# A change to a kernel

A Trainium2 kernel in Tile. Each change is traced through the code before it is run; then its result is given, and at the end why.

## The inputs

From the reference program:

~~~python
D_MODEL = 1024
BATCH = 1
SEQ = 256
DEPTH = 2
DEC_BATCH = 8
DEC_SEQ = 1
PAST_LEN = 1024
PAGE_SIZE = 128
N_A_LAYERS = DEPTH // 2
N_B_LAYERS = DEPTH - N_A_LAYERS
SSM_GROUP = 16
N_SSM_GROUPS = D_MODEL // SSM_GROUP
SSM_STATE = 64
DT_MIN = 1e-3
DT_MAX = 1e-1
DIL_WINDOWS = (128, 512, 2048)
DIL_RATES = (1, 4, 16)
N_DIL = 3
HEADS_PER_GROUP = 8
HEAD_DIM = 64
ATTN_WIDTH = HEADS_PER_GROUP * HEAD_DIM
D_FF = 2816
EPS = 1e-6
NEG = -1e30
kernel_name = 'yoco_s5_dilated_alibi_macaron'
~~~

The reference program's inputs, by name, type and shape:

~~~text
x_prompt: float32 [1, 256, 1024]
x_sample: float32 [8, 1, 1024]
state_ssm_re: float32 [1, 8, 64, 64]
state_ssm_im: float32 [1, 8, 64, 64]
cache_kv_w128: float32 [8, 128, 2, 8, 64]
cache_kv_w512: float32 [8, 512, 2, 8, 64]
cache_kv_w2048: float32 [8, 1024, 2, 8, 64]
norm_ffn1: float32 [2, 1024]
ffn1_w_in: float32 [2, 1024, 5632]
ffn1_w_out: float32 [2, 2816, 1024]
norm_mix: float32 [2, 1024]
norm_ffn2: float32 [2, 1024]
ffn2_w_in: float32 [2, 1024, 5632]
ffn2_w_out: float32 [2, 2816, 1024]
norm_kv: float32 [1024]
norm_final: float32 [1024]
ssm_log_dt: float32 [1, 64]
ssm_lambda_re: float32 [1, 64, 64]
ssm_lambda_im: float32 [1, 64, 64]
ssm_b_re: float32 [1, 64, 64, 16]
ssm_b_im: float32 [1, 64, 64, 16]
ssm_c_re: float32 [1, 64, 16, 64]
ssm_c_im: float32 [1, 64, 16, 64]
ssm_d: float32 [1, 64, 16]
glu_w: float32 [1, 1024, 2048]
glu_b: float32 [1, 2048]
attn_w_q: float32 [1, 1024, 1536]
attn_w_kv: float32 [1024, 3072]
attn_w_o: float32 [1, 512, 1024]
~~~

## The kernel

This version passes the check below. Parts that the changes do not touch are left out, as marked.

~~~python
import contextlib
import math
import numpy as np
import concourse.bass as bass
from concourse import mybir
F32 = mybir.dt.float32
F32R = mybir.dt.float32r
I32 = mybir.dt.int32
AF = mybir.ActivationFunctionType
ALU = mybir.AluOpType
AX = mybir.AxisListType
PSUM = bass.MemoryType.PSUM
P = 128
KC = 8
NPR = 256
NS = 8
N = NPR + NS
HC = 22
# ... lines 19 to 48 stand in the diff
MIRROR_STEPS = 3
LAG_STEPS = 4
PARAM_STEPS = 8
WARM0, WARM1 = 12, 6
NBLK = 4 * (2 * HC * KC + HC * KC) + 16 * KC + 12 * KC + 24 * KC + 8 * 4
def weight_plan():
    plan = []
# ... lines 56 to 70 left out
    for kind, j in KVQ:
        for g in range(3):
            c = 4 * g + j if kind == "q" else 8 * g + (4 if kind == "v" else 0) + j
            plan.append(("attn_w_q" if kind == "q" else "attn_w_kv", 0, [(k, c) for k in range(KC)]))
# ... lines 75 to 78 left out
class Program:
    def __init__(self, tc, I, O):
        self.tc, self.nc, self.I, self.O = tc, tc.nc, I, O
# ... lines 82 to 95 left out
    def name(self, s):
        self.uid += 1
        return f"{s}_{self.uid}"
    def T(self, pool, shape, tag, dt=F32, bufs=1):
        return pool.tile(list(shape), dt, tag=tag, name=self.name(tag), bufs=bufs)
    def bank(self, tag):
        pool, n = self.ps[tag]
        return pool.tile([P, 512], F32, tag=tag, bufs=n, name=self.name(tag))
# ... lines 104 to 107 left out
    def ts(self, out, a, s1, op0, s2=None, op1=None, eng=None):
        e = eng or self.nc.vector
        if op1 is None:
            e.tensor_scalar(out=out, in0=a, scalar1=s1, scalar2=None, op0=op0)
        else:
            e.tensor_scalar(out=out, in0=a, scalar1=s1, scalar2=s2, op0=op0, op1=op1)
    def stt(self, out, a, s, b, op0, op1):
        self.nc.vector.scalar_tensor_tensor(out=out, in0=a, scalar=s, in1=b, op0=op0, op1=op1)
    def tt(self, out, a, b, op, eng=None):
        (eng or self.nc.vector).tensor_tensor(out=out, in0=a, in1=b, op=op)
    def mul(self, out, a, b, eng=None):
        self.tt(out, a, b, ALU.mult, eng)
    def add(self, out, a, b, eng=None):
        self.tt(out, a, b, ALU.add, eng)
    def sub(self, out, a, b, eng=None):
        self.tt(out, a, b, ALU.subtract, eng)
# ... lines 124 to 133 left out
    def high(self):
# ... lines 135 to 138 left out
        if self.plan[n][0] == "attn_w_o":
            x = self.T(self.kv, [P, 2, 1024], "vc", F32R, bufs=4)
            hi, lo = x[:, 0], x[:, 1]
        else:
            hi = self.T(self.wp, [P, 1024], "whi", F32R, bufs=3)
            lo = self.T(self.wp, [P, 1024], "wlo", F32R, bufs=3)
        self.nc.scalar.copy(hi[:, :m], self.raws[n][:, :m])
        self.conv.append([(hi[:, i:i + P], lo[:, i:i + P]) for i in range(0, m, P)])
        self.todo.append((lo[:, :m], self.raws[n][:, :m], hi.bitcast(F32)[:, :m]))
    def low(self, n=None):
        while self.todo and (n is None or n > 0):
            self.sub(*self.todo.pop(0), eng=self.nc.gpsimd if self.lows in self.pool_lows else None)
# ... lines 151 to 166 left out
    def block(self, name, layer, c, acts, k0=0, tag="mm"):
        w = self.slab(name, layer, [(k0 + k, c) for k in range(len(acts))])
        pt = self.bank(tag)
        for k, a in enumerate(acts):
            self.mm3(pt[:, :N], w[k], a, k == 0, k == len(acts) - 1)
        self.high()
        return pt
    def pair(self, specs, acts, tag="mm", between=None, at=0):
        n = len(acts)
        mm = self.nc.tensor.matmul
        ws = [self.slab(name, layer, [(k0 + k, c) for k in range(n)], i) for i, (name, layer, c, k0) in enumerate(specs)]
        pts = [self.bank(tag)[:, :N] for _ in specs]
        for pt, w in zip(pts, ws):
# ... lines 180 to 182 left out
        for pt, w in zip(pts, ws):
# ... lines 184 to 188 left out
            self.high()
# ... lines 190 to 194 left out
    def split(self, pool, tag, src, scale=None, mid=None):
        nc = self.nc
        hi = self.T(pool, [P, N], tag + "h", F32R)
        lo = self.T(pool, [P, N], tag + "l", F32R)
# ... lines 199 to 242 left out
        pt = self.bank("aux")
# ... lines 244 to 252 left out
    def parts(self):
        ss, sq = self.ss
        hi = self.T(self.wk, [P, N], "t1", F32R, bufs=2)
        lo = self.T(self.wk, [P, N], "t2", F32R, bufs=2)
# ... lines 257 to 266 left out
    def hg(self, c, which, tag="hg"):
        g = self.gains[:, which, c:c + 1]
        return self.split(self.act, f"{tag}{c}", self.h[c], g)
    def ffn(self, which, layer, hg, post, norm, filler=iter(()), hurry=False):
# ... lines 271 to 273 left out
        for third, (a, b) in enumerate(THIRDS):
            hid = []
            for i in range(a, b):
                t1 = self.T(self.wk, [P, N], "t1", bufs=2) if r is not None else None
                if i == 0:
# ... lines 279 to 289 left out
                    t1 = self.T(self.wk, [P, N], "t1", bufs=2)
# ... lines 291 to 326 left out
    def build(self):
        tc, nc, I = self.tc, self.nc, self.I
# ... lines 329 to 331 left out
            tc.tile_pool(name="weights", bufs=1) as self.wp,
# ... lines 333 to 336 left out
        ):
# ... lines 338 to 348 left out
            self.ident = self.cp.tile([P, P], F32, name="ident")
            with tc.tile_pool(name="s5", bufs=1) as self.s5:
# ... lines 351 to 366 left out
                hg = []
# ... lines 368 to 374 left out
                def add(a, b):
                    self.add(sq[a], sq[a], sq[b])
# ... lines 377 to 408 left out
                hg = self.s5_mixer(self.banks(some, "ps1", aux=1))
# ... lines 410 to 412 left out
            with tc.tile_pool(name="kvp", bufs=1) as self.kv:
# ... lines 414 to 431 left out
                hg, nxt2 = nxt, []
# ... lines 433 to 437 left out
                hg = self.attention(nxt2, kvt)
# ... lines 439 to 450 left out
    def s5_load(self):
        nc, I, s5 = self.nc, self.I, self.s5
# ... lines 453 to 456 left out
        self.s0 = s5.tile([P, 2, GP, NS], F32, name="s0")
# ... lines 458 to 481 left out
        self.ts(c, c, 1.0, ALU.add, eng=e)
# ... lines 483 to 490 left out
        self.ts(k, k, 12582912.0, ALU.add, eng=e)
# ... lines 492 to 504 left out
    def s5_build(self):
        nc, I, s5 = self.nc, self.I, self.s5
# ... lines 507 to 549 left out
        bank = self.bank("auxq")
# ... lines 551 to 564 left out
        self.ts(self.glub, self.glub, 0.5, ALU.mult, eng=pg)
        fetch(0, "br", "bc")
        for _ in range(PARAM_STEPS):
            yield
        for q in range(4):
            for k in range(4):
                nc.scalar.copy(qr[32 * (3 - k):32 * (3 - k) + 32, :, q], qn[32 * q:32 * q + 32, :, k])
            if q % 2:
                yield
        e = [u, [sm("e") for _ in range(2)]]
        tp = [sm("tp") for _ in range(2)]
# ... lines 576 to 585 left out
        def rotation():
            e_, m = e, 1
            while m < 32:
                n = min(GP, 256 // m)
                for g in range(0, GP, n):
                    gs = slice(g, g + n)
                    big = [self.T(s5, [P, 256], f"P{j}", bufs=1) for j in range(2)]
                    eb = [e_[0][j][:, gs, None].to_broadcast([P, n, m]) for j in range(2)]
# ... lines 594 to 602 left out
            self.ts(rot[1][:, :, 0], e_[0][1], -1.0, ALU.mult, eng=pg)
        rots = rotation()
        ni = self.T(s5, [P, 4, 4, 32], "A", bufs=1)
# ... lines 606 to 608 left out
        hv = ((slice(0, 64), slice(0, 16)), (slice(64, 128), slice(16, 32)))
        spare = self.inj[0][:, 28:32].rearrange("p (o g) q -> p o (g q)", o=2)
        place = {}
        def matrices(c):
            bbz, g0 = bbz2[c % 2], g02[c % 2]
            gs = slice(4 * c, 4 * c + 4)
            br, bc = src["br"], src["bc"]
            tn = [bank[:, 256:].rearrange("p (a b c) -> p a b c", a=4, b=4), self.T(s5, [P, 4, 4, 16], "D1", bufs=1)]
            qb = [qr[:, j, :, gs, None].to_broadcast([P, 4, 4, 16]) for j in range(2)]
            pg.memset(self.Tm[:, gs], 0.0)
            for o, op in enumerate((ALU.subtract, ALU.add)):
                self.mul(tn[0], br[:, o], qb[0])
                self.mul(tn[1], br[:, 1 - o], qb[1])
                nv = ni.rearrange("p g b t -> p b g t")
                for k in range(2):
                    bs = slice(2 * k, 2 * k + 2)
# ... lines 625 to 629 left out
            cr, ci = (bc[:, k, :, None, :].to_broadcast([P, 4, 4, 16]) for k in (2, 3))
            pr, pi, npi = (z[:, gs, 1:5, None].to_broadcast([P, 4, 4, 16]) for z in (ap[0], ap[1], nap))
            for o, (y0, y1) in enumerate(((pr, pi), (npi, pr))):
# ... lines 633 to 638 left out
                self.sub(out, tg[0], tg[1], pg)
# ... lines 640 to 645 left out
            cb = [self.ccs[:, j, None, gs, None].to_broadcast([P, 2, 4, 16]) for j in range(2)]
            for j in range(2):
                self.mul(tb[j], bc[:, 0:2], cb[j], pg)
            for ps_, cs in hv:
                self.sub(bbz[0][ps_, :, cs], tb[0][ps_, 0], tb[1][ps_, 1], pg)
                self.add(bbz[1][ps_, :, cs], tb[0][ps_, 1], tb[1][ps_, 0], pg)
                nc.scalar.copy(g0[0][ps_, :, cs], bc[ps_, 2])
                nc.scalar.mul(g0[1][ps_, :, cs], bc[ps_, 3], -1.0)
# ... lines 654 to 656 left out
        def lags(c):
            bbz, g0 = bbz2[c % 2], g02[c % 2]
            gs = slice(4 * c, 4 * c + 4)
            for o in range(2):
                x = place.pop((c, o))
                for ps_, cs in hv:
                    nc.scalar.copy(self.G[o][ps_, gs, :, cs], x[ps_])
            for _ in range(LAG_STEPS):
                yield
            kp = self.bank("aux")
            for part in range(2):
                for o in range(2):
                    for j in range(4):
# ... lines 670 to 674 left out
                        nc.tensor.matmul(out, bbz[o][:, j], rhs, start=(o == 0), stop=(o == 1),
                                         tile_position=(0, 32 * j))
# ... lines 677 to 681 left out
            for j in range(4):
                for s in range(4):
                    nc.scalar.copy(self.Tm[32 * s:32 * s + 32, c * 4 + j, s:4], ks[32 * j:32 * j + 32, 0:4 - s])
# ... lines 685 to 690 left out
        def spread():
            going = []
            for n in range(5 * KC + LAG_STEPS + 5):
# ... lines 694 to 704 left out
                if n in (5 * KC + 1, 5 * KC + 2):
                    clear(("A", "br")[n - 5 * KC - 1])
                yield
        yield from spread()
        for _ in rots:
# ... lines 710 to 712 left out
        for _ in range(MIRROR_STEPS):
            yield
        nc.scalar.copy(rot[0][:, :, 1:32], rot[0][:, :, 63:32:-1])
        yield
        nc.scalar.mul(rot[1][:, :, 1:32], rot[1][:, :, 63:32:-1], -1.0)
    def s5_up(self, c):
        nc = self.nc
        h, g = self.h[c], self.gains[:, 1, c:c + 1]
# ... lines 721 to 728 stand in the diff
        for j in range(4):
            for s in range(4):
                nc.tensor.matmul(pt[32 * s:32 * s + 32, j * 80:j * 80 + 80], self.ident[:, 32 * j:32 * j + 32],
                                 up[:, s], start=True, stop=True, tile_position=(0, 32 * s))
    def s5_scale(self, c, rr):
        u = self.ur[c] = self.T(self.act, [P, 4, 80], f"hg{c}h")
        self.mul(u, self.selb.pop(c)[:, :320].rearrange("p (a b) -> p a b", b=80),
                 rr[:, None, :].to_broadcast([P, 4, 80]))
    def s5_mixer(self, pool):
        nc, wk, s5 = self.nc, self.wk, self.s5
        pg = nc.gpsimd
        self.selb = {}
        for c in range(4):
            self.s5_sel(c, "mm" if c else "aux")
# ... lines 743 to 750 stand in the diff
                for i, z in enumerate(self.ss):
                    nc.tensor.matmul(out, self.ones.bitcast(F32)[:, 0:32], cols(z, s), start=(i == 0), stop=(i == 1),
                                     tile_position=(0, 32 * s))
        for c in range(4, 8):
            self.s5_up(c)
        self.s5_sel(4, "mm")
# ... lines 757 to 759 left out
        acc, glu, hg = [], [], []
# ... lines 761 to 764 left out
        big = [self.T(s5, [P, GP // 2, NS], f"D{j}", bufs=1) for j in range(2)]
        pg.tensor_copy(big[0][:, 0, 0:1], rr[:, 0:1])
        for gs in (slice(0, 16), slice(16, 32)):
            ab = [self.ap[j][:, gs, 1, None].to_broadcast([P, GP // 2, NS]) for j in range(2)]
            self.cmul([self.fins[:, j, gs] for j in range(2)], [self.s0[:, j, gs] for j in range(2)], ab, big, pg)
        xs = [z[:, 0:8].rearrange("p g q -> p (g q)")[:, :592].rearrange("p (o g m) -> p o g m", o=2, g=4)
# ... lines 771 to 779 left out
        wide = lambda z, gs, n=64: z[:, None, gs].to_broadcast([P, 2, 4, n])
        def stage_m(c):
            gs = slice(4 * c, 4 * c + 4)
            tmp = zb["t"] = self.T(s5, [P, 2, 4, 64], "A")
# ... lines 784 to 791 left out
        def decay(c):
            gs = slice(4 * c, 4 * c + 4)
            nc.scalar.copy(dec[:, :, 1:], self.mag4[:, gs, None].to_broadcast([P, 4, 63]))
        def stage_s(c):
            tmp = zb["t"]
            self.add(wb[:, 0], wb[:, 0], tmp[:, 1])
            self.sub(wb[:, 1], wb[:, 1], tmp[:, 0])
            z = zb[c] = self.T(s5, [P, 2, 4, 64], "br")
            flat = lambda x: x.rearrange("p a b -> p (a b)")
            for o in range(2):
                nc.vector.tensor_tensor_scan(out=flat(z[:, o]), data0=flat(dec), data1=flat(wb[:, o]), initial=0.0,
                                             op0=ALU.mult, op1=ALU.add)
            if c < KC - 1:
                decay(c + 1)
        def stage_x(c):
            z = zb.pop(c)
            gs = slice(4 * c, 4 * c + 4)
            x = xs[c % 2]
# ... lines 810 to 815 left out
            nc.scalar.copy(x[:, :, :, 0:8], self.s0[:, :, gs])
            xv = x[:, :, :, 9:73]
            self.mul(xv, z, wide(rot[0], gs), e)
# ... lines 819 to 824 left out
            self.sub(xv[:, 0], xv[:, 0], q[1], e)
            self.add(xv[:, 1], xv[:, 1], q[0], e)
        def last(c):
            nc.scalar.copy(self.fin[:, :, 4 * c:4 * c + 4], xs[c % 2][:, :, :, 72])
        def stage_y(c):
            x, u = xs[c % 2], self.ur[c]
            yp = self.bank("aux")
            for s in range(4):
                c0 = 0 if s == 0 else 8
                d0 = 0 if s == 0 else 8 + 64 * s
                for k in range(3):
                    for j in range(4):
# ... lines 837 to 841 left out
                        nc.tensor.matmul(yp[32 * j:32 * j + 32, d0:72 + 64 * s], w, a,
                                         start=(k == 0), stop=(k == 2), tile_position=(0, 32 * j))
            y = yp[:, :N]
            nc.scalar.activation(y, y, AF.Gelu_apprx_tanh)
            hi, lo = (self.T(self.act, [P, N], f"hid{c}{z}", F32R) for z in "hl")
            nc.scalar.copy(hi, y)
            return y, hi, lo
        def stage_g(c, i):
            if i == 0:
                if c == 0:
                    glu.extend(self.bank("mm") for _ in range(2 * NB))
# ... lines 853 to 856 left out
            if i == 2 * NB - 1 and c % 2:
                self.high()
        def gate(o, pv, pz):
            t1 = self.T(wk, [P, N], "t1", bufs=2)
            t2 = self.T(wk, [P, N], "t2", bufs=2)
            nc.scalar.activation(t2, pz[:, :N], AF.Tanh, bias=self.glub[:, 8 + o:9 + o], scale=0.5)
            nc.scalar.activation(t1, pv[:, :N], AF.Identity, bias=self.glub[:, o:o + 1], scale=0.5)
# ... lines 864 to 872 stand in the diff
                self.low()
            self.flush()
        decay(0)
        for _ in range(WARM1):
            nc.tensor.matmul(vb[:, 0, :P], self.ones.bitcast(F32), self.ones.bitcast(F32), start=True, stop=True)
        self.s5_scale(0, rr)
# ... lines 879 to 883 left out
        for t in range(KC + 2):
# ... lines 885 to 894 left out
            if t >= 2:
                y, hi, lo = parts.pop(t - 2)
                self.sub(lo, y, hi.bitcast(F32))
                acc.append((hi, lo))
# ... lines 899 to 908 left out
        nc.sync.dma_start(self.O["sp"], self.fin)
        nc.sync.dma_start(self.O["ss"], self.fins)
# ... lines 911 to 913 left out
        p2 = [self.bank("aux")]
# ... lines 915 to 919 left out
        self.high()
        self.mm3(p2[0][:, :N], w[7], acc[7], False, True)
        t1 = gate(1, glu[2], glu[3])
        self.high()
        out(0, *t0)
        p2.append(self.block(*specs(2)[1], acc))
        out(1, *t1)
        out(2, *gate(2, *p2))
        for o in range(3, KC):
            ps = [self.block(*s, acc) for s in specs(o)]
            self.low(1)
            out(o, *gate(o, *ps))
# ... lines 932 to 938 stand in the diff
        self.dmask = kv.tile([P, 8, 64], F32, name="dmask")
        nc.sync.dma_start(self.dmask, I["dmask"])
        self.sel = kv.tile([P, 4], F32, name="sel")
        nc.sync.dma_start(self.sel, I["sel"])
        self.SS = [kv.tile([P, 323], F32, name=f"SS{q}") for q in range(2)]
        self.vs = kv.tile([P, 4, 3, NS], F32, name="vs")
        self.pn = kv.tile([P, 4, 3, NS], F32, name="pn")
        self.pr = kv.tile([P, 2, 3, 4], F32, name="pr")
# ... lines 947 to 949 left out
        self.load_k(0)
        self.v2 = None
        for q in range(2):
            for i in range(3):
                if q == 0 or i != 1:
                    self.load_v(q, i)
    def fetch(self, n):
        for _ in range(min(n, len(self.loads))):
            self.loads.pop(0)()
    def load_k(self, j):
        def load(q, g):
            t = self.T(self.kv, [P, 4, NKEY[g]], f"kc{g}", bufs=2)
# ... lines 962 to 966 left out
    def load_v(self, q, i):
        def load(b):
            if b == 0:
                if i < 2 or q == 0:
                    v = self.T(self.kv, [P, 4, 512], "vc", bufs=4)
# ... lines 972 to 977 left out
    def kvq(self, kind, g, j, acts, t, mid):
        nc, kv = self.nc, self.kv
        if kind == "q":
            pt = self.block("attn_w_q", 0, 4 * g + j, acts)
            x = self.T(self.act, [P, N], f"hid{4 + g}{'hl'[j % 2]}")
            self.stt(x, pt[:, :N], 0.125, self.rq, ALU.mult, ALU.mult)
            t[kind, g] = x
            mid()
            self.low()
# ... lines 987 to 1012 stand in the diff
        nc.gpsimd.memset(qb, 0.0)
# ... lines 1014 to 1023 stand in the diff
        for g, c0 in enumerate((0, 194, 129)):
            kc = self.kc.pop((j, q, g))
            for b in range(4):
                nc.tensor.matmul(pt[32 * b:32 * b + 32, c0:c0 + NKEY[g]], t["qb"][:, g, 4 * q + b], kc[:, b],
                                 start=True, stop=True, tile_position=(0, 32 * b))
        self.add(self.SS[q], self.sbias if j == 0 else self.SS[q], pt[:, :323])
    def exps(self, *ss):
        nc, kv = self.nc, self.kv
        ms = [self.T(kv, [P, 1], "m", bufs=4) for _ in ss]
        ls = [self.T(kv, [P, 1], "l", bufs=4) for _ in ss]
        for s, m, l in zip(ss, ms, ls):
            nc.vector.tensor_reduce(out=m, in_=s, axis=AX.X, op=ALU.max, negate=True)
            nc.scalar.activation(s, s, AF.Exp, bias=m, accum_out=l)
        return ls
    def scale(self, ss, ls):
# ... lines 1039 to 1101 stand in the diff
        self.sl = self.exps(*self.SS)
    def sample_norms(self):
        self.scale(self.SS, self.sl)
    def sample_turn(self, q):
        nc = self.nc
        z = self.bank("aux")
        ps_ = slice(64 * q, 64 * q + 64)
        for i, (c0, n) in enumerate(self.TILES):
            if i == 2:
                c0, n = c0 - 64 * q, n + 64 * q
            nc.tensor.transpose(z[:n, i * P:(i + 1) * P], self.SS[q][:, c0:c0 + n], self.ident)
        pT = self.T(self.kv, [P, 384], "spT", bufs=2)
        nc.scalar.copy(pT[:, 0:256], z[:, 0:256])
        nc.scalar.copy(pT[ps_, 256:384], z[ps_, 256:384])
        self.spT[q] = pT
    def sample_new(self):
        nc = self.nc
        for q in range(2):
            for g, c in enumerate(self.NEW):
                self.ts(self.pr[:, q, g], self.sel, self.SS[q][:, c:c + 1], ALU.mult)
        z = self.bank("aux")
# ... lines 1123 to 1126 left out
        for q in range(2):
            nc.scalar.copy(self.pn[:, :, :, 4 * q:4 * q + 4], zv[:, :, q].rearrange("p j (g b) -> p j g b", g=3))
    def sample_values(self, q):
        nc, kv = self.nc, self.kv
        o = self.bank("aux")
        for i, (c0, n) in enumerate(self.TILES):
            r0 = 64 * q if i == 2 else 0
            for b in range(4):
                nc.tensor.matmul(o[32 * b:32 * b + 32, :],
                                 self.spT[q][r0:r0 + n, i * P + 32 * b:i * P + 32 * b + 32], self.vc[q, i][:, b],
                                 start=(i == 0), stop=(i == 2), tile_position=(r0, 32 * b))
        om = self.om[q] = self.T(kv, [P, 4, NKEY[0]], "kc0", bufs=2).rearrange(
            "p a b -> p (a b)")[:, :512].rearrange("p (a b) -> p a b", b=64)
        self.mul(om, o.rearrange("p (a b) -> p a b", b=64), self.dmask)
    def sample_out(self, *js):
        nc, kv = self.nc, self.kv
        if js[0] == 0:
            z = self.bank("aux")
            zv = z[:, :32].rearrange("p (j b) -> p j b", b=NS)
# ... lines 1146 to 1148 left out
                                     self.om[q][:, 2 * j:2 * j + 2].rearrange("p a b -> p (a b)"),
                                     self.sel, start=True, stop=True)
            self.mo = self.T(kv, [P, 4, NS], "mo")
            nc.scalar.copy(self.mo, zv)
        a = slice(js[0], js[-1] + 1)
        self.mul(self.pn[:, a], self.pn[:, a], self.vs[:, a])
        for g in range(3):
# ... lines 1156 to 1163 stand in the diff
                   for j in range(4)]
        self.om, self.spT = {}, {}
        self.parts()
        t = [{} for _ in range(4)]
        parts = list(PARTS)
        def due(n):
            while parts and parts[0][0] <= n:
                part, *a = parts.pop(0)[1:]
                if part in ("scores", "probs", "norms", "turn", "tokens", "values", "sample_q", "sample_scores"):
# ... lines 1173 to 1175 left out
        for kind, j in KVQ:
            for g in range(3):
                self.kvq(kind, g, j, hq if kind == "q" else hkv, t[j], lambda: due(n + 0.5))
# ... lines 1179 to 1181 left out
            if (kind, j) == ("k", 0):
                self.rq = self.norm("r")
        hg = []
        ws, pts = [], []
        for o in range(WO):
# ... lines 1187 to 1189 left out
            pts.append(self.bank("mm" if o < 4 else "aux"))
# ... lines 1191 to 1193 left out
        for o in range(KC):
# ... lines 1195 to 1197 left out
            else:
                if o % 2 == 0:
                    w = self.slab("attn_w_o", 0, [(k, o + i) for i in range(2) for k in range(4)])
                pt = self.bank("mm")
                for k in range(4):
                    self.mm3(pt[:, :N], w[4 * (o % 2) + k], self.mg[k], k == 0, k == 3)
            self.add(self.h[o], self.h[o], pt[:, :N])
            self.flush()
            hg.append(self.hg(o, 6))
            self.square(o, ("sq", "t1", "t2")[o % 3])
            if o == KC - 1:
                self.flush()
            self.low()
# ... lines 1211 to 1226 stand in the diff
        sb[:, h, 0:128] = -sl[0] * (128 - np.arange(128))
        sb[:, h, 130:194] = -sl[2] * 16 * (64 - np.arange(64))
        sb[:, h, 195:323] = -sl[1] * 4 * (128 - np.arange(128))
    dm = np.zeros((4, 32, 8))
    dm[:, np.arange(8), np.arange(8)] = 1.0
    sel = np.zeros((4, 32, 4))
    for b in range(4):
        sel[b, :, b] = 1.0
    f = lambda a: np.ascontiguousarray(a.astype(np.float32))
    return {"bias": f(bias), "sbias": f(sb.reshape(P, 323)), "dmask": f(np.repeat(dm.reshape(P, 8, 1), 64, 2)),
            "sel": f(sel.reshape(P, 4)), "ident": np.eye(P, dtype=np.float32)}
def _pair(a):
    a = a.reshape((GP, 2, 64) + a.shape[2:])
    a = np.moveaxis(a, 0, 2)
    return a.reshape((P, GP) + a.shape[3:])
# ... lines 1242 to 1248 stand in the diff
    ldt = np.broadcast_to(v["ssm_log_dt"][0][:, None], (64, 64))
    A["ssm"] = np.stack([_pair(v["ssm_lambda_re"][0]), _pair(v["ssm_lambda_im"][0]), _pair(ldt)], 1)
    A["glub"] = v["glu_b"][0].reshape(16, P).T
    A["s0"] = np.stack([_pair(v[f"state_ssm_{z}"][0].transpose(1, 2, 0)) for z in ("re", "im")], 1)
    bc = [_pair(v["ssm_b_re"][0]), _pair(v["ssm_b_im"][0]),
          _pair(v["ssm_c_re"][0].transpose(0, 2, 1)), _pair(v["ssm_c_im"][0].transpose(0, 2, 1))]
    A["bc"] = np.stack(bc, 1).reshape(P, 4, KC, 4, 16).transpose(2, 0, 1, 3, 4)
    br = np.stack(bc[:2], 0).reshape(2, 4, 32, KC, 4, 16).transpose(3, 2, 0, 1, 4, 5)
    A["br"] = np.tile(br, (1, 4, 1, 1, 1, 1))
    dd = np.zeros((4, 32, KC, 32), np.float32)
    d = v["ssm_d"][0].reshape(KC, 4, 32)
    dd[:, np.arange(32), :, np.arange(32)] = d.transpose(2, 1, 0)
    A["dd"] = dd.reshape(P, KC, 32)
    caches = [v["cache_kv_w128"], v["cache_kv_w512"][:, ::4], v["cache_kv_w2048"][:, ::16]]
    for n, c in enumerate(caches):
        n_k = c.shape[1]
        k = c[:, :, 0].reshape(2, 4, n_k, 4, P)
        kc = np.zeros((4, 2, P, 4, n_k + 1), np.float32)
        o = 0 if n == 0 else 1
        kc[..., o:o + n_k] = k.transpose(3, 0, 4, 1, 2)
        A[f"kc{n}"] = kc
        A[f"vc{n}"] = c[:, :, 1].reshape(8, n_k, 512).transpose(1, 0, 2)
    return {k: np.ascontiguousarray(a) for k, a in A.items()}
_OUT = {"y": (P, KC, N), "kv": (24, P, N), "sp": (P, 2, GP), "ss": (P, 2, GP, NS)}
def kernel(**inputs):
# ... lines 1274 to 1276 left out
    v = {k: np.asarray(a) for k, a in inputs.items()}
    arrays = _arrays(v)
    nc = bacc.Bacc("TRN2", target_bir_lowering=False, num_devices=1)
    I = {k: nc.dram_tensor(f"in_{k}", a.shape, mybir.dt.from_np(a.dtype), kind="ExternalInput").ap()
         for k, a in arrays.items()}
    I["w"] = nc.dram_tensor("in_w", (NBLK * P * P,), F32, kind="ExternalInput").ap()
    O = {k: nc.dram_tensor(f"out_{k}", s, F32, kind="ExternalOutput").ap() for k, s in _OUT.items()}
    with tile.TileContext(nc) as tc:
        prog = Program(tc, I, O)
        prog.build()
    assert prog.woff == NBLK, (prog.woff, NBLK)
    w = np.empty((NBLK * P * P,), np.float32)
    off = 0
    for name, layer, blocks in prog.plan:
        m = v[name] if name == "attn_w_kv" else v[name][layer]
        n = len(blocks)
        dst = w[off:off + n * P * P].reshape(P, n, P)
        for i, (k, c) in enumerate(blocks):
            dst[:, i] = m[k * P:(k + 1) * P, c * P:(c + 1) * P]
        off += n * P * P
    arrays["w"] = w
# ... lines 1298 to 1303 stand in the diff
    sp = [unpair(r["out_sp"][:, k])[None, None] for k in range(2)]
    ss = [unpair(r["out_ss"][:, k]).transpose(2, 0, 1)[None] for k in range(2)]
    c = np.ascontiguousarray
    return (c(y[None, :NPR]), c(y[NPR:, None]), c(sp[0]), c(sp[1]),
            c(kv[0][None, 128:NPR]), c(kv[1][None, :NPR]), c(kv[2][None, :NPR]),
            c(ss[0]), c(ss[1]),
            c(kv[0][NPR:, None]), c(kv[1][NPR:, None]), c(kv[2][NPR:, None]))
~~~

## The check

Each version is built for the chip and then run in the instruction-level simulator with its race detector on. The run must end, and the outputs must be finite and agree with the reference within bounds. A version can fail by a data race, a semaphore race, a deadlock, NaN or inf, wrong values, a read of memory that it has not written, or a refusal by the build. The simulator fills memory that was never written with NaN and refuses most reads of bytes that still belong to an earlier tile. Tile gives a tile its slot at its first write; tiles of one tag take their slots in the order in which the code first writes them, while other ready work may be reordered; a deadlock over slots is found when the kernel is built.

## Change 1, to the kernel above

~~~diff
--- before.py
+++ after.py
@@ -19,30 +19,30 @@
 GP = 32
 EPS = 1e-6
 DIL = (1, 4, 16)
+ORDER = np.concatenate([np.arange(NPR, N), np.arange(NPR).reshape(-1, 4).T.ravel()])
 NCACHE = (128, 128, 64)
 NKEY = (129, 129, 65)
 THIRDS = ((0, 8), (8, 15), (15, 22))
 KVQ = (('k', 0), ('q', 0), ('k', 1), ('q', 1), ('q', 2), ('k', 2), ('k', 3), ('q', 3), ('v', 0), ('v', 1), ('v', 2), ('v', 3))
-PARTS = ((5.5, 'scores', 0, 1), (5.5, 'sample_q', 0), (6, 'scores', 0, 0), (6.5, 'probs', 0, 0), (7.5, 'norms', 0, 0),
-         (8, 'probs', 0, 1), (8, 'sample_scores', 0, 1), (8, 'sample_scores', 0, 0), (8.5, 'turn', 0, 0, 0),
-         (9, 'turn', 0, 0, 2), (9, 'load_k', 1), (10, 'norms', 0, 1), (10.5, 'turn', 0, 1, 0), (10.5, 'turn', 0, 0, 1),
-         (11.5, 'scores', 1, 0), (12, 'probs', 1, 0), (12, 'turn', 0, 1, 2), (12.5, 'norms', 1, 0), (13, 'turn', 0, 1, 1),
-         (13.5, 'scores', 1, 1), (13.5, 'probs', 1, 1), (13.5, 'sample_q', 1), (14, 'sample_scores', 1, 0),
-         (14, 'sample_scores', 1, 1), (14, 'load_k', 2), (15, 'norms', 1, 1), (15.5, 'turn', 1, 1, 0),
-         (15.5, 'turn', 1, 1, 1), (15.5, 'turn', 1, 0, 0), (16.5, 'turn', 1, 0, 2), (17.5, 'turn', 1, 1, 2),
-         (18, 'scores', 2, 1), (18.5, 'probs', 2, 1), (18.5, 'sample_q', 2), (19, 'turn', 1, 0, 1), (19.5, 'scores', 2, 0),
-         (20, 'sample_scores', 2, 1), (20, 'norms', 2, 1), (20, 'sample_scores', 2, 0), (20.5, 'load_k', 3),
-         (21, 'probs', 2, 0), (23, 'norms', 2, 0), (24, 'turn', 2, 0, 0), (24, 'turn', 2, 0, 1), (24, 'sample_q', 3),
-         (24.5, 'turn', 2, 0, 2), (24.5, 'scores', 3, 0), (25, 'sample_scores', 3, 1), (25, 'probs', 3, 0),
-         (25, 'sample_scores', 3, 0), (25, 'turn', 2, 1, 0), (26, 'turn', 2, 1, 1), (26, 'turn', 2, 1, 2),
-         (26, 'scores', 3, 1), (26, 'probs', 3, 1), (26, 'tokens', 0, 0), (26.5, 'tokens', 0, 1), (27, 'norms', 3, 0),
-         (27.5, 'tokens', 0, 2), (27.5, 'sample_probs'), (28, 'sample_norms'), (28, 'values', 0), (28.5, 'tokens', 1, 0),
-         (28.5, 'turn', 3, 0, 0), (28.5, 'sample_turn', 0), (28.5, 'turn', 3, 0, 2), (29, 'sample_new'),
-         (29.5, 'sample_turn', 1), (29.5, 'sample_values', 0), (30, 'tokens', 1, 1), (30, 'load_v', 1, 1),
-         (30.5, 'tokens', 1, 2), (31, 'norms', 3, 1), (31.5, 'turn', 3, 1, 0), (31.5, 'high'), (31.5, 'turn', 3, 0, 1),
-         (32, 'turn', 3, 1, 1), (32, 'tokens', 2, 0), (32.5, 'values', 1), (33, 'sample_values', 1), (33, 'tokens', 2, 2),
-         (33.5, 'tokens', 2, 1), (33.5, 'high'), (34, 'high'), (34.5, 'sample_out', 0, 1, 2), (34.5, 'tokens', 3, 0),
-         (35, 'values', 2), (36, 'high'), (36.5, 'tokens', 3, 1), (37, 'turn', 3, 1, 2), (37.5, 'sample_out', 3),
+PARTS = ((5.5, 'sample_q', 0), (5.5, 'scores', 0, 0), (6, 'scores', 0, 1), (6.5, 'probs', 0, 0), (7, 'probs', 0, 1),
+         (7.5, 'norms', 0, 0), (8, 'sample_scores', 0, 1), (8, 'sample_scores', 0, 0), (8.5, 'norms', 0, 1),
+         (9, 'turn', 0, 0, 0), (9, 'load_k', 1), (9.5, 'turn', 0, 0, 1), (10, 'turn', 0, 1, 0), (10.5, 'turn', 0, 1, 1),
+         (11.5, 'scores', 1, 0), (12, 'scores', 1, 1), (12.5, 'probs', 1, 0), (13, 'probs', 1, 1), (13.5, 'sample_q', 1),
+         (13.5, 'norms', 1, 0), (14, 'sample_scores', 1, 0), (14, 'sample_scores', 1, 1), (14, 'load_k', 2),
+         (14.5, 'norms', 1, 1), (15, 'turn', 1, 0, 0), (15.5, 'turn', 1, 0, 1), (16, 'turn', 1, 1, 0),
+         (16.5, 'turn', 1, 1, 1), (18, 'scores', 2, 0), (18.5, 'scores', 2, 1), (18.5, 'sample_q', 2),
+         (19, 'probs', 2, 0), (19.5, 'probs', 2, 1), (20, 'sample_scores', 2, 1), (20, 'norms', 2, 0),
+         (20, 'sample_scores', 2, 0), (20.5, 'load_k', 3), (21, 'norms', 2, 1), (21.5, 'turn', 2, 0, 0),
+         (22, 'turn', 2, 0, 1), (22.5, 'turn', 2, 1, 0), (23, 'turn', 2, 1, 1), (24, 'sample_q', 3),
+         (24, 'scores', 3, 0), (24.5, 'scores', 3, 1), (25, 'sample_scores', 3, 1), (25, 'sample_scores', 3, 0),
+         (25, 'probs', 3, 0), (25.5, 'probs', 3, 1), (26, 'tokens', 0, 0), (26, 'norms', 3, 0), (26.5, 'norms', 3, 1),
+         (27, 'sample_probs'), (27.5, 'tokens', 0, 1), (27.5, 'tokens', 0, 2),
+         (28, 'sample_norms'), (28, 'values', 0), (28.5, 'turn', 3, 0, 0), (28.5, 'turn', 3, 0, 1), (28.5, 'tokens', 1, 0),
+         (29, 'sample_turn', 0), (29, 'sample_new'), (29.5, 'sample_turn', 1), (29.5, 'sample_values', 0),
+         (30, 'turn', 3, 1, 0), (30, 'load_v', 1, 1), (30.5, 'tokens', 1, 1), (31, 'tokens', 1, 2),
+         (31.5, 'turn', 3, 1, 1), (31.5, 'high'), (32, 'values', 1), (32, 'tokens', 2, 0), (33, 'sample_values', 1),
+         (33.5, 'tokens', 2, 1), (33.5, 'high'), (34, 'tokens', 2, 2), (34, 'high'), (34.5, 'sample_out', 0, 1, 2),
+         (34.5, 'tokens', 3, 0), (35, 'values', 2), (36, 'high'), (36.5, 'tokens', 3, 1), (37.5, 'sample_out', 3),
          (37.5, 'tokens', 3, 2), (38, 'values', 3))
 WO = 3
 POOL_LOWS = (2, 3, 5, 6, 7, 8, 9, 12, 14, 17, 22, 23, 25, 28, 29, 30, 31, 33, 36, 37, 39, 40, 42)
@@ -721,8 +721,8 @@
         up = self.upk[c % 4]
         e = (lambda out, x: nc.scalar.activation(out, x, AF.Copy, scale=g)) if c > 3 else (
             lambda out, x: self.ts(out, x, g, ALU.mult))
-        e(up[:, :, 8:72], h[:, :NPR].rearrange("p (m s) -> p s m", s=4))
-        e(up.rearrange("p s (a b) -> p (s a) b", b=8)[:, 0::39], h[:, None, NPR:].to_broadcast([P, 2, NS]))
+        e(up[:, :, 8:72], h[:, NS:].rearrange("p (s m) -> p s m", s=4))
+        e(up.rearrange("p s (a b) -> p (s a) b", b=8)[:, 0::39], h[:, None, :NS].to_broadcast([P, 2, NS]))
     def s5_sel(self, c, tag):
         nc, up = self.nc, self.upk[c % 4]
         pt = self.selb[c] = self.bank(tag)
@@ -743,8 +743,8 @@
         vb = pool.tile([P, 2, 512], F32, tag="vv", bufs=1, name="auxv")
         wb = pool.tile([P, 2, 4, 64], F32, tag="ww", bufs=1, name="auxw")
         pt = wb.rearrange("p a b c -> p (a b c)")
-        prompt = lambda z, s: z[:, :NPR].rearrange("p (m s) -> p s m", s=4)[:, s]
-        sample = lambda z, s: z[:, None, NPR:].to_broadcast([P, 2, NS])
+        prompt = lambda z, s: z[:, NS + 64 * s:NS + 64 * s + 64]
+        sample = lambda z, s: z[:, None, :NS].to_broadcast([P, 2, NS])
         for s in range(4):
             x = pt[32 * s:32 * s + 32]
             for out, cols in ((x[:, 8:72], prompt), (x[:, :80].rearrange("p (a b) -> p a b", b=8)[:, 0::9], sample)):
@@ -864,9 +864,7 @@
             return t1, t2
         def out(o, t1, t2):
             self.stt(t1, t2, 1.0, t1, ALU.add, ALU.mult)
-            h = self.h[o][:, :NPR].rearrange("p (m s) -> p m s", s=4)
-            self.add(h, h, t1[:, NS:].rearrange("p (s m) -> p m s", s=4))
-            self.add(self.h[o][:, NPR:], self.h[o][:, NPR:], t1[:, :NS])
+            self.add(self.h[o], self.h[o], t1)
             self.square(o)
             hg.append(self.hg(o, 2))
             if o < KC - 1:
@@ -932,7 +930,7 @@
         return hg
     def attn_load(self):
         nc, I, kv = self.nc, self.I, self.kv
-        self.bias = kv.tile([P, 1152], F32, name="bias")
+        self.bias = kv.tile([P, 2, 384], F32, name="bias")
         nc.sync.dma_start(self.bias, I["bias"])
         self.sbias = kv.tile([P, 323], F32, name="sbias")
         nc.sync.dma_start(self.sbias, I["sbias"])
@@ -987,26 +985,35 @@
             return
         b = 8 * g + (4 if kind == "v" else 0) + j
         pt = self.block("attn_w_kv", 0, b, acts)
-        if kind == "v":
-            x = self.T(self.act, [P, N], f"hid7{'hl'[g % 2]}")
+        out = self.O["kv"][b]
+        if kind == "k":
+            x = t[kind, g] = self.T(kv, [P, N], f"k{g}", bufs=2)
+            self.mul(x, pt[:, :N], self.rkv)
+            nc.sync.dma_start(out, x)
+        elif g == 0:
+            x = t[kind, 0] = self.T(self.act, [P, N], f"hid7{'hl'[j % 2]}")
+            self.mul(x, pt[:, :N], self.rkv)
+            nc.sync.dma_start(out, x)
+            nc.gpsimd.tensor_copy(self.vs[:, j, 0], x[:, :NS])
         else:
-            x = self.T(kv, [P, N], f"k{g}", bufs=2)
-        self.mul(x, pt[:, :N], self.rkv)
-        nc.sync.dma_start(self.O["kv"][b], x)
-        t[kind, g] = x
-        if kind == "v":
-            nc.gpsimd.tensor_copy(self.vs[:, j, g], x[:, NPR:])
+            if g == 1:
+                t[kind, 1] = self.T(kv, [P, 4, 2, 64], "xv", bufs=2)
+            x, xs = t[kind, 1][:, :, g - 1], self.vs[:, j, g]
+            self.mul(x, pt[:, NS:N].rearrange("p (s m) -> p s m", s=4), self.rkv[:, NS:].rearrange("p (s m) -> p s m", s=4))
+            self.mul(xs, pt[:, :NS], self.rkv[:, :NS])
+            nc.sync.dma_start(out[:, NS:].rearrange("p (s m) -> p s m", s=4), x)
+            nc.sync.dma_start(out[:, :NS], xs)
         mid()
         self.low()
-    def tokens(self, j, g, t):
+    def tokens(self, j, i, t):
         nc = self.nc
-        x = t["v", g]
-        vt = self.T(self.kv, [P, 2, P], f"vt{g}", bufs=2)
+        vt = t["vt", i] = self.T(self.kv, [P, 2, P], f"vt{i}", bufs=2)
         z = self.bank("aux")
         for k in range(2):
-            nc.tensor.transpose(z[:, k * P:(k + 1) * P], x[:, k * P:(k + 1) * P], self.ident)
+            x = t["v", 0][:, NS + k * P:NS + (k + 1) * P] if i == 0 else (
+                t["v", 1][:, 2 * i - 2 + k].rearrange("p g m -> p (g m)"))
+            nc.tensor.transpose(z[:, k * P:(k + 1) * P], x, self.ident)
         nc.scalar.copy(vt, z[:, :256].rearrange("p (a b) -> p a b", b=P))
-        t["vt", g] = vt
     def sample_q(self, j, t):
         nc, kv = self.nc, self.kv
         qb = t["qb"] = self.T(kv, [P, 3, NS, 32], "qb")
@@ -1014,10 +1021,10 @@
         for g in range(3):
             for k in range(2):
                 ps_ = slice(64 * k, 64 * k + 64)
-                nc.gpsimd.tensor_copy(qb[ps_, g, :, 2 * j + k], t["q", g][ps_, NPR:])
+                nc.gpsimd.tensor_copy(qb[ps_, g, :, 2 * j + k], t["q", g][ps_, :NS])
             for q in range(2):
                 nc.gpsimd.tensor_copy(self.kc[j, q, g][:, :, 128 if g == 0 else 0],
-                                      t["k", g][:, NPR + 4 * q:NPR + 4 * q + 4])
+                                      t["k", g][:, 4 * q:4 * q + 4])
     def sample_scores(self, j, q, t):
         nc = self.nc
         pt = self.bank("aux")
@@ -1039,63 +1046,55 @@
         for s, l in zip(ss, ls):
             self.nc.vector.reciprocal(l, l)
             self.nc.scalar.activation(s, s, AF.Copy, scale=l)
-    def scores(self, j, k, t):
+    def scores(self, j, i, t):
         nc, kv = self.nc, self.kv
-        ps_ = slice(64 * k, 64 * k + 64)
-        sl = 2.0 ** (-(2 * j + k) / 3.0)
-        b0, b1, b2 = (self.bank("aux") for _ in range(3))
-        dst = ((b0, 0), (b0, 256), (b1, 0))
-        for g in range(3):
-            kt, qt = t["k", g], t["q", g]
-            z, o = dst[g]
-            nc.tensor.matmul(z[:, o:o + 256], qt[ps_, 128:256], kt[ps_, 0:256], start=True, stop=True)
-            nc.tensor.matmul(b2[:, g * P:(g + 1) * P], qt[ps_, 0:128], kt[ps_, 0:128], start=True, stop=True)
-        s1 = self.T(kv, [P, 768], "S1", bufs=2)
-        s0 = self.T(kv, [P, 384], "S0", bufs=2)
-        self.stt(s1[:, 0:512], self.bias[:, 0:512], sl, b0[:, :512], ALU.mult, ALU.add)
-        self.stt(s1[:, 512:768], self.bias[:, 512:768], sl, b1[:, :256], ALU.mult, ALU.add)
-        self.stt(s0, self.bias[:, 768:1152], sl, b2[:, :384], ALU.mult, ALU.add)
-        t["p", k] = s1, s0
+        if i == 0:
+            t["p"] = [self.T(kv, [P, 2, 384], "S", bufs=3) for _ in range(2)]
+        zs = [self.bank("aux") for _ in range(2)]
+        q0 = NS + 128 * i
+        for k, z in enumerate(zs):
+            ps_ = slice(64 * k, 64 * k + 64)
+            nc.tensor.matmul(z[:, 0:256], t["q", 0][ps_, q0:q0 + 128], t["k", 0][ps_, NS:], start=True, stop=True)
+        for g in (1, 2):
+            for s in range(2):
+                for k, z in enumerate(zs):
+                    ps_, c = slice(64 * k, 64 * k + 64), slice(q0 + 64 * s, q0 + 64 * s + 64)
+                    nc.tensor.matmul(z[64 * s:64 * s + 64, 192 + 64 * g:256 + 64 * g], t["q", g][ps_, c],
+                                     t["k", g][ps_, c], start=True, stop=True, tile_position=(64 * k, 64 * s))
+        for k, z in enumerate(zs):
+            self.stt(t["p"][k][:, i], self.bias[:, i], 2.0 ** (-(2 * j + k) / 3.0), z[:, :384], ALU.mult, ALU.add)
     def probs(self, j, k, t):
+        t["p", k] = [t["p"][k][:, i] for i in range(2)]
         t["l", k] = self.exps(*t["p", k])
     def norms(self, j, k, t):
         self.scale(t["p", k], t["l", k])
-    def turn(self, j, k, g, t):
+    def turn(self, j, k, i, t):
         nc = self.nc
-        s1, s0 = t["p", k]
-        if j == 2:
-            if k == 0:
-                t["b", g] = self.T(self.act, [P, 2, P], f"hg{6 + g // 2}{'hl'[g % 2]}")
-            pt = self.T(self.act, [P, 2 * P], f"hg{2 * k + g // 2}{'hl'[g % 2]}"), t["b", g][:, k]
-        else:
-            if g == 0:
-                t["pt", k] = self.T(self.kv, [P, 3, 384], "PT", bufs=4)
-            pt = t["pt", k][:, g, 0:256], t["pt", k][:, g, 256:384]
+        if i == 0:
+            t["pt", k] = self.T(self.kv, [P, 3, 2, P], "PT", bufs=6)
         z = self.bank("aux")
-        nc.tensor.transpose(z[:, 0:128], s0[:, g * P:(g + 1) * P], self.ident)
-        for kk in range(2):
-            nc.tensor.transpose(z[:, 128 + kk * P:256 + kk * P],
-                                s1[:, g * 256 + kk * P:g * 256 + (kk + 1) * P], self.ident)
-        copy = nc.vector.tensor_copy if g == 1 else nc.scalar.copy
-        if j == 2:
-            for x, c in zip(pt, (slice(0, 256), slice(256, 384))):
-                copy(x, z[:, c])
-        else:
-            copy(t["pt", k][:, g], z[:, :384])
-        t["pt", k, g] = pt
+        for c in range(3):
+            nc.tensor.transpose(z[:, c * P:(c + 1) * P], t["p", k][i][:, c * P:(c + 1) * P], self.ident)
+        copy = nc.vector.tensor_copy if i == 1 else nc.scalar.copy
+        copy(t["pt", k][:, :, i], z[:, :384].rearrange("p (a b) -> p a b", b=P))
     def values(self, j, t):
         nc = self.nc
         z = self.bank("aux")
-        for g in range(3):
-            for kk in range(2):
-                for k in range(2):
-                    nc.tensor.matmul(z[64 * k:64 * k + 64, kk * P:256], t["vt", g][:, kk, 64 * k:64 * k + 64],
-                                     t["pt", k, g][kk],
-                                     start=(g == 0 and kk == 0), stop=(g == 2 and kk == 1),
-                                     tile_position=(0, 64 * k))
+        for c in range(2):
+            for k in range(2):
+                hs = slice(64 * k, 64 * k + 64)
+                nc.tensor.matmul(z[hs, 0:256], t["vt", 0][:, c, hs],
+                                 t["pt", k][:, c].rearrange("p a b -> p (a b)"),
+                                 start=(c == 0), stop=False, tile_position=(0, 64 * k))
+        for s in range(4):
+            for k in range(2):
+                hs, c = slice(64 * k, 64 * k + 64), 64 * (s % 2)
+                nc.tensor.matmul(z[hs, 64 * s:64 * s + 64], t["vt", 1 + s // 2][:, s % 2, hs],
+                                 t["pt", k][:, 2, s // 2, c:c + 64], start=False, stop=(s == 3),
+                                 tile_position=(0, 64 * k))
         hi, lo = self.mg[j]
-        nc.scalar.copy(hi[:, :NPR], z[:, :NPR])
-        self.sub(lo[:, :NPR], z[:, :NPR], hi.bitcast(F32)[:, :NPR])
+        nc.scalar.copy(hi[:, NS:], z[:, :NPR])
+        self.sub(lo[:, NS:], z[:, :NPR], hi.bitcast(F32)[:, NS:])
     TILES = ((0, 128), (195, 128), (130, 64))
     NEW = (128, 194, 129)
     def sample_probs(self):
@@ -1156,8 +1155,8 @@
             self.add(self.mo[:, a], self.mo[:, a], self.pn[:, a, g])
         for j in js:
             hi, lo = self.mg[j]
-            nc.scalar.copy(hi[:, NPR:], self.mo[:, j])
-            self.sub(lo[:, NPR:], self.mo[:, j], hi.bitcast(F32)[:, NPR:])
+            nc.scalar.copy(hi[:, :NS], self.mo[:, j])
+            self.sub(lo[:, :NS], self.mo[:, j], hi.bitcast(F32)[:, :NS])
     def attention(self, hq, hkv):
         nc = self.nc
         self.mg = [(self.T(self.act, [P, N], f"hid{j}h", F32R), self.T(self.act, [P, N], f"hid{j}l", F32R))
@@ -1211,16 +1210,17 @@
         return hg
 def _tables():
     neg = -1e30
-    i = np.arange(256)
-    bias = np.zeros((P, 1152), np.float64)
-    full = np.zeros((3, 256, 256))
+    i = ORDER[NS:]
+    bias = np.zeros((P, 2, 384), np.float64)
     for g in range(3):
         slope = 2.0 ** (-8.0 * (8 * g + 1) / 24.0)
         diff = i[:, None] - i[None, :]
         ok = (diff >= 0) & (diff % DIL[g] == 0) & (diff <= (128, 512, 2048)[g])
-        full[g] = np.where(ok, -slope * diff, neg)
-        bias[:, g * 256:(g + 1) * 256] = full[g][128:]
-        bias[:, 768 + g * 128:768 + (g + 1) * 128] = full[g][:128, :128]
+        full = np.where(ok, -slope * diff, neg)
+        for s in range(4):
+            q = slice(64 * s, 64 * s + 64)
+            c = slice(0, 256) if g == 0 else slice(192 + 64 * g, 256 + 64 * g)
+            bias[64 * (s % 2):64 * (s % 2) + 64, s // 2, c] = full[q, :] if g == 0 else full[q, q]
     sb = np.zeros((4, 32, 323))
     for h in range(8):
         sl = [2.0 ** (-8.0 * (8 * g + h + 1) / 24.0) for g in range(3)]
@@ -1242,7 +1242,7 @@
 def _arrays(v):
     A = dict(_tables())
     x = np.concatenate([v["x_prompt"][0], v["x_sample"][:, 0]], 0)
-    A["x"] = x.T.reshape(KC, P, N).transpose(1, 0, 2)
+    A["x"] = x[ORDER].T.reshape(KC, P, N).transpose(1, 0, 2)
     g = [v["norm_ffn1"][0], v["norm_mix"][0], v["norm_ffn2"][0], v["norm_ffn1"][1], v["norm_kv"],
          v["norm_mix"][1], v["norm_ffn2"][1], v["norm_final"]]
     A["gains"] = np.stack(g).reshape(8, KC, P).transpose(2, 0, 1)
@@ -1298,6 +1298,8 @@
     r = run_bass_kernel_spmd(nc, [{f"in_{k}": a for k, a in arrays.items()}], core_ids=[0]).results[0]
     y = r["out_y"].transpose(2, 1, 0).reshape(N, KC * P)
     kv = r["out_kv"].reshape(3, 2, 4 * P, N).transpose(0, 3, 1, 2).reshape(3, N, 2, 8, 64)
+    back = np.argsort(ORDER)
+    y, kv = y[back], kv[:, back]
     def unpair(a):
         a = a.reshape((2, 64, GP) + a.shape[2:])
         return np.moveaxis(a, 2, 0).reshape((64, 64) + a.shape[3:])
~~~

### Trace

1. Hunks in order.
 - `ORDER`: sample rows 256..263 first, then prompt tokens residue-major (token 4m+s at position 8+64s+m). `PARTS` is rewritten.
 - `s5_up` and the `prompt`/`sample` lambdas read `h` and `self.ss` at `NS:` and `:NS`.
 - `out` adds `t1` directly.
 - `bias` becomes [P,2,384].
 - `kvq` gains tag `xv` (2 slots of 2048 B) and writes `vs` directly for g=1,2.
 - `tokens` takes i, tag `vt{i}`. `sample_q` moves to `:NS`.
 - `scores` uses two aux banks and tag `S` (3 slots). `turn` uses `PT` (6 slots of 3072 B).
 - `values` accumulates in one bank. `sample_out`, `_tables`, `_arrays` and `kernel` follow the order.

2. Is the permutation inverted correctly? `x[ORDER]` puts token ORDER[p] at position p. `back = np.argsort(ORDER)` is the inverse of a permutation, so `y[back]` is in token order, with samples at 256..263, and `kv[:, back]` acts on the N axis of [3,N,2,8,64]. The slices `:NPR` and `NPR:` then mean what they meant before.

3. Does S5 see the same sequence? Old `prompt` took column m, phase s at token 4m+s. The new `z[:, NS + 64*s:NS + 64*s + 64]` holds tokens 4m+s for m=0..63. In `s5_up`, `h[:, NS:]` as "(s m)" gives the same [P,4,64], and `h[:, None, :NS]` is the samples. At the end, `stage_y` writes `d0 = 0` to 72 for s=0 and 8+64s to 72+64s otherwise: samples at 0..7, then s-major. The old `out` undid exactly that with `t1[:, NS:]` as "(s m)"; now h has that layout, so `self.add(self.h[o], self.h[o], t1)` matches elementwise. The scan input layout (`pt`, 80 columns) is unchanged.

4. `scores`, j=0, i=0: q0=8. For g=0, `z[:, 0:256]` gets 128 queries against all 256 keys. For g=1,2 and s=0, columns q0..q0+63 of q against the same columns of k go to z[0:64, 256:320] and z[0:64, 320:384]; s=1 writes partitions 64..127. At i=1, q0=136, giving residues 2 and 3. Is dropping cross-residue keys right? For rates 4 and 16, `diff % DIL[g] == 0` requires equal residue mod 4, so the others were masked to neg. Every element of `z[:, :384]` that `stt` reads has been written: 256 columns on all partitions and 128 on both halves.

5. Does a later `start=True` harm an earlier product in that bank? The Trainium skill's PSUM page says first_mm clears written-bits and not data; each score block is a single matmul with no later accumulation. Row tiles: k=0 uses rows 0..63 into `zs[0]`, k=1 rows 64..127 into `zs[1]`, so two row tiles never share a bank, which is the case that page warns of. Column tiles `64 * s` match the output partitions.

6. Bias: `bias[64 * (s % 2)..., s // 2, c]` with c=0:256 for g=0 and `192 + 64 * g` for g=1,2 matches the score columns. `i = ORDER[NS:]` makes diff use real token numbers. Each row has diff=0, so no row is fully masked, and the row maximum is finite in size.

7. `turn`: chunk c=2 is columns 256..383, so its transpose has partitions 0..63 = g1 keys m and 64..127 = g2 keys m. It is stored at `t["pt", k][:, :, i]`, i.e. [P,3,128] on both sides of the copy. `tokens` i=1, k=0 transposes `t["v", 1][:, 0]`, [P,2,64] flattened contiguous (g m); i=2, k=1 takes index 3. `values` for s=3 uses `t["vt", 2][:, 1, hs]` with `t["pt", k][:, 2, 1, 64:128]`: residue 3 on both. The g order along the partitions agrees.

8. Accumulation in `values`: c=0, k=0 starts quadrants 0,1 for 256 columns; c=0, k=1 starts quadrants 2,3. Then c=1 and s=0..3 add with start=False on columns whose bits are set. No later first_mm touches those quadrants before the copy. `stop` on the last 64 columns only (s=3), in the last matmul of each k. Result columns are residue-major, going to `hi[:, NS:]`; `sample_out` fills `:NS`, so all of mg is written.

9. Are parts run before their data? By `KVQ`, q0 is n=3..5, q1 9..11, k2 15..17, q3 21..23, v0 24..26, v1 27..29, v2 30..32, v3 33..35 (the counter's step is left out; the zero-based reading is taken from `due(n + 0.5)` and the old 5.5 entries). sample_q and scores at 5.5 follow q0 g=2, since `t[kind, g] = x` precedes `mid()`. Scores 1 at 11.5, 2 at 18 and 3 at 24 are covered. probs come at 6.5, 12.5, 19 and 25, each after both i. Norms precede turns for all j. tokens 0,1 at 27.5 follow v0 g=2 (26); 1,1 at 30.5 follow 29; 2,1 at 33.5 follow 32; 3,1 at 36.5 follow 35. values at 28, 32, 35 and 38 follow their tokens and turns. The list is sorted, so no entry is held behind a later one.

10. Could a slot cycle arise? `S`: j=1 takes the third slot and one of j=0's, whose last reader is turn 0,1,1 at 10.5, before 11.5. j=1 ends at 16.5 before 18; j=2 at 23 before 24. `PT`: two tiles per j fill six; turn 3,0,0 at 28.5 needs values 0 at 28, listed earlier; turn 3,1,0 at 30 likewise. `xv`: j=2 first write at n=31 needs tokens 0,2 (27.5); j=3 at n=34 needs tokens 1,2 (31). `hid7h`: v2 at n=30 needs tokens 0,0 (26); `hid7l` at 33 needs tokens 1,0 (28.5). `vt` for j=2 follows values 0, and for j=3 values 1. `l` (4 slots): sample_probs at 27 follows norms 3,0 and 3,1 at 26 and 26.5. `qb`: 13.5, 18.5 and 24 each follow the preceding sample_scores at 8, 14 and 20. k and q tiles: k2 at 15 and k3 at 18 follow their predecessors' scores and sample_q.

11. Sample side: load_k, load_v, sample_values and high keep their relative order; sample_turn precedes sample_values for each q. `vs[:, j, g]` is written by Vector for g=1,2 and by GpSimd for g=0 before sample_out at 34.5 and 37.5. After the DMA from `xs`, that slice of `vs` is only read.

12. Operand legality: `pt[:, NS:N]` is one PSUM input with one SBUF input on VectorE, and both sides are [P,4,64]. GpSimd copies read only SBUF tiles. DMA shapes agree on the DRAM and SBUF sides.

13. Space: `S` 9216 against 9216 before, `PT` 18432 against 18432, `bias` −1536, `xv` +4096: a growth of 2560 B per partition. The pool totals are left out, so this cannot be formed against the limit.

14. Weighing: no numerical, ordering or slot fault was found. The riskiest new access is the packed g1/g2 product in `values`, closed by `t["v", 1][:, 2 * i - 2 + k].rearrange("p g m -> p (g m)")` agreeing with chunk 2 of `turn`. What remains open is the space growth and unseen lines that might assume token order. The forecast is a pass.

Verdict before the run: it passes the check (chance of passing: 82 in 100).

### Result

The version passed the check.

## Why change 1 passed

A near version deadlocked:

~~~text
DeadlockException: Deadlock detected!
Tile PT_1675_11102 (needed by I-11107, InstTensorCopy from kernel.py::1079) is waiting for a slot of tag 'PT' of pool 'kvp' (bufs=6); all of that tag's slots are held by PT_1493_10092, PT_1503_10140, PT_1554_10424, PT_1564_10473, PT_1617_10788, PT_1627_10836.
Tile wraw_1685_11151 (needed by I-11152, InstDMACopy from kernel.py::131) is waiting for a slot of tag 'wraw' of pool 'weights' (bufs=3); all of that tag's slots are held by wraw_1649_10964, wraw_1664_11044, wraw_1670_11092.
If the tiles on a line above must be live at the same time, raise bufs= for their tag or give some of them another tag.
  line 1284, in kernel: with tile.TileContext(nc) as tc:
~~~

From that version to this one:

~~~diff
--- before.py
+++ after.py
@@ -37,6 +37,6 @@
          (24, 'scores', 3, 0), (24.5, 'scores', 3, 1), (25, 'sample_scores', 3, 1), (25, 'sample_scores', 3, 0),
          (25, 'probs', 3, 0), (25.5, 'probs', 3, 1), (26, 'tokens', 0, 0), (26, 'norms', 3, 0), (26.5, 'norms', 3, 1),
-         (27, 'sample_probs'), (27, 'turn', 3, 0, 0), (27.5, 'tokens', 0, 1), (27.5, 'tokens', 0, 2),
-         (28, 'sample_norms'), (28, 'values', 0), (28.5, 'turn', 3, 0, 1), (28.5, 'tokens', 1, 0),
+         (27, 'sample_probs'), (27.5, 'tokens', 0, 1), (27.5, 'tokens', 0, 2),
+         (28, 'sample_norms'), (28, 'values', 0), (28.5, 'turn', 3, 0, 0), (28.5, 'turn', 3, 0, 1), (28.5, 'tokens', 1, 0),
          (29, 'sample_turn', 0), (29, 'sample_new'), (29.5, 'sample_turn', 1), (29.5, 'sample_values', 0),
          (30, 'turn', 3, 1, 0), (30, 'load_v', 1, 1), (30.5, 'tokens', 1, 1), (31, 'tokens', 1, 2),
@@ -1091,5 +1091,5 @@
                 hs, c = slice(64 * k, 64 * k + 64), 64 * (s % 2)
                 nc.tensor.matmul(z[hs, 64 * s:64 * s + 64], t["vt", 1 + s // 2][:, s % 2, hs],
-                                 t["pt", k][:, 2, s // 2, c:c + 64], start=False, stop=True,
+                                 t["pt", k][:, 2, s // 2, c:c + 64], start=False, stop=(s == 3),
                                  tile_position=(0, 64 * k))
         hi, lo = self.mg[j]
~~~

The place that could most easily have broken is the `PT` tag. `turn` allocates `self.T(self.kv, [P, 3, 2, P], "PT", bufs=6)` once per (j, k), so j=0, 1 and 2 fill all six slots before j=3. A j=0 slot is free only after `values` 0 has read it.

In this version `(28, 'values', 0)` stands before `(28.5, 'turn', 3, 0, 0)`, and `(32, 'values', 1)` and `(35, 'values', 2)` are not needed by the eighth tile, which takes the other j=0 slot.

The near version listed `(27, 'turn', 3, 0, 0)` before `values` 0. Its message shows a seventh `PT` tile needed by an InstTensorCopy from kernel.py::1079, which counted from the hunk headers is the last line of `turn`, its `copy(...)`, with six earlier `PT` tiles holding every slot. The read that would free one came later in the code. The other difference between the two versions, `stop=(s == 3)` in `values`, allocates no tile. The `wraw` wait in the same message is likely knock-on, from weights queued behind the blocked work; the message does not name that link.

The rule comes from the message and the check: a tag's tiles get slots in code order of first write, and a full tag waits on release. Tile found it while building, so no program reached a chip.

The trace in hindsight. Step 10 decided it: "turn 3,0,0 at 28.5 needs values 0 at 28, listed earlier" is the very order that the near version breaks, and its count of six slots matches the six `PT` holders in the message. Step 9 inferred the part counter, whose step is left out, and said so; step 13 could not form the space total. The pass settles both doubts for this build, and the unseen lines that step 14 left open, as far as the simulator goes.

To carry over. When a schedule list is reordered around a tag with a fixed number of slots and each engine issues in the order written (`tc.manual_schedule()`, as in this kernel), count the tiles in code order and check that the last reader of an old tile is listed before the first write of the tile that needs its slot.
